# A change to a kernel

A Trainium2 kernel in raw Bass. Each change is traced through the code before it is run; then its result is given, and at the end why.

## The inputs

From the reference program:

~~~python
D_MODEL = 1024
BATCH = 1
SEQ = 128
DEPTH = 2
DEC_BATCH = 1
DEC_SEQ = 256
PAST_LEN = 128
GRID_W = 64
Q_BLOCK = 128
ROPE_BASE = 10000.0
NORM_EPS = 1e-6
DIFF_HEADS = 4
DIFF_QK_DIM = 32
DIFF_V_DIM = 2 * DIFF_QK_DIM
MLA_HEADS = 4
MLA_Q_RANK = 256
MLA_KV_RANK = 128
MLA_NOPE_DIM = 64
MLA_ROPE_DIM = 32
MLA_V_DIM = 64
GQA_HEADS = 8
GQA_KV_HEADS = 2
GQA_HEAD_DIM = 64
GQA_GROUP = GQA_HEADS // GQA_KV_HEADS
MIX_WIDTH = DIFF_HEADS * DIFF_V_DIM + MLA_HEADS * MLA_V_DIM + GQA_HEADS * GQA_HEAD_DIM
IN_SIZES = (DIFF_HEADS * 2 * DIFF_QK_DIM, DIFF_HEADS * 2 * DIFF_QK_DIM, DIFF_HEADS * DIFF_V_DIM,
            MLA_Q_RANK, MLA_KV_RANK, MLA_ROPE_DIM,
            GQA_HEADS * GQA_HEAD_DIM, GQA_KV_HEADS * GQA_HEAD_DIM, GQA_KV_HEADS * GQA_HEAD_DIM)
PEER_HEADS = 8
PEER_N_KEYS = 128
PEER_N_EXPERTS = PEER_N_KEYS * PEER_N_KEYS
PEER_KEY_DIM = 256
PEER_TOPK = 16
PEER_BLOCK = 128
kernel_name = "hybrid_diffusion_peer_trunk_step"
~~~

The reference program's inputs, by name, type and shape:

~~~text
x_prompt: float32 [1, 128, 1024]
x_sample: float32 [1, 256, 1024]
c: float32 [1, 1024]
cache_diff_k: float32 [1, 2, 128, 4, 2, 32]
cache_diff_v: float32 [1, 2, 128, 4, 64]
cache_mla_ckv: float32 [1, 2, 128, 128]
cache_mla_krope: float32 [1, 2, 128, 32]
cache_gqa_k: float32 [1, 2, 128, 2, 64]
cache_gqa_v: float32 [1, 2, 128, 2, 64]
c_ctx: float32 [1024]
w_mod: float32 [2, 1024, 6144]
b_mod: float32 [2, 6144]
w_in: float32 [2, 1024, 1952]
diff_lambda: float32 [2, 4, 32]
diff_subln_g: float32 [2, 64]
mla_q_norm_g: float32 [2, 256]
mla_kv_norm_g: float32 [2, 128]
mla_w_uq: float32 [2, 256, 384]
mla_w_ukv: float32 [2, 128, 512]
gqa_q_norm_g: float32 [2, 64]
gqa_k_norm_g: float32 [2, 64]
w_out: float32 [2, 1024, 1024]
ln1_g: float32 [2, 1024]
ln1_b: float32 [2, 1024]
ln2_g: float32 [2, 1024]
ln2_b: float32 [2, 1024]
peer_wq: float32 [2, 1024, 2048]
peer_keys: float32 [2, 8, 2, 128, 128]
peer_u: float32 [2, 16384, 1024]
peer_v: float32 [2, 16384, 1024]
~~~

## The kernel

This version passes the check below. Parts that the changes do not touch are left out, as marked.

~~~python
import math
from contextlib import ExitStack
import concourse.bass as bass
from concourse import mybir
F32 = mybir.dt.float32
I32 = mybir.dt.int32
U32 = mybir.dt.uint32
ALU = mybir.AluOpType
ACT = mybir.ActivationFunctionType
X = mybir.AxisListType.X
P = 128
D = 1024
KT = D // P
L = 2
PAST = 128
GRID_W = 64
EPS = 1e-6
ALPHA = (2 * L) ** 0.25
N_EXP = 128 * 128
TOPK = 16
R_HEADS = 8
SLOTS = R_HEADS * TOPK
AQ, AK, AV, CQ, CKV, KR, GQ, GK, GV, WIN = 0, 256, 512, 768, 1024, 1152, 1184, 1696, 1824, 1952
CA_K, CA_V, CA_CKV, CA_KR, CA_GK, CA_GV, CA_N = 0, 256, 512, 640, 672, 800, 928
G_Q, G_K, G_SUB, G_KV, G_CQ, G_N = 0, 64, 128, 192, 320, 576
WT = 2048 + 256
IN_T = 8
IN_C = WIN // IN_T
OUT_T = 4
WQ_T = 8
MOD_T = 4
UQ_N = 384
UKV_N = 512
MATS = 20
SCALE = [32 ** -0.5] * 8 + [96 ** -0.5] * 4 + [64 ** -0.5] * 8
RING = 15
WRING = 3
HALF = SLOTS // 2
STRIP = 512
GELU_C = (2 / math.pi) ** 0.5
RROWS = 2
BLOCKS = {"P": (0,), "S": (1, 2)}
KEYS = {"P": 1, "S": 3}
KV = 3840
AREA = KV + 3968
def lambda_init(l):
    return 0.8 - 0.6 * math.exp(-0.3 * l)
COST = {"mod": 2.8, "ln1": (5.5, 2.8), "h_t": 2.5, "win": 6.8, "prep": (1.2, 7, 2.6, 3), "k_t": 2, "q_t": 4, "q_rope": 1.5,
        "qm_t": 1, "cache_t": 2, "kv_mla": 5, "heads": 2, "mix": 1, "wout": 3.6, "ln_x": (2.5, 5.2, 2.5),
        "ln_h": (5.2, 2.5), "route": 1.5, "topk": 4.7, "pick": (4.4, 6.5, 4.4, 6.5), "fin": (1.3, 6.5, 2.5), "idx_t": 1}
def cost_of(x):
    c = COST[x[0]]
    return c[x[4]] if type(c) is tuple else c
PREP_PIECES = {"P": 2, "S": 4}
HEAD_TURNS = 3
WIN_ORDER = (3, 4, 5, 6, 7, 0, 1, 2)
def ln1_steps(l, s, b):
    return [("ln1", l, s, b, 0), ("ln1", l, s, b, 1), ("h_t", l, s, b, 0)]
def win_steps(l, s):
    out = []
    for n in WIN_ORDER:
        out.append(("win", l, s, n, 0))
        if n == 4:
            out += [("prep", l, s, b, 0) for b in BLOCKS[s]]
        if n == 7:
            out += [("prep", l, s, b, i) for b in BLOCKS[s] for i in range(1, max(PREP_PIECES[s] - 1, 2))]
    if s == "S":
        out += [("prep", l, s, b, 3) for b in BLOCKS[s]]
    return out
def key_steps(l, s):
    out = [("k_t", l, s, b, 0) for b in BLOCKS[s]]
    if s == "S":
        out += [("cache_t", l, s, 0, 0)]
    return out + [("kv_mla", l, s, 0, 0)]
def block_steps(l, s, b):
    out = [("q_t", l, s, b, 0), ("q_rope", l, s, b, 0), ("qm_t", l, s, b, 0)]
    out += [("heads", l, s, b, i) for i in range(MATS + HEAD_TURNS)]
    out += [("mix", l, s, b, 0), ("h_t", l, s, b, 1)]
    out += [("wout", l, s, b, n) for n in range(OUT_T)]
    out += [("ln_x", l, s, b, i) for i in range(3)] + [("ln_h", l, s, b, i) for i in range(2)] + [("h_t", l, s, b, 2)]
    for n in range(WQ_T + 1):
        out += [("route", l, s, b, n)]
        if n >= 2:
            out += [("topk", l, s, b, n - 2)]
        if n - 2 == R_HEADS // 2 - 1:
            out += [("pick", l, s, b, i) for i in (0, 1)]
    return out + [("topk", l, s, b, R_HEADS - 1)] + [("pick", l, s, b, i) for i in (2, 3)] + [("idx_t", l, s, b, 0)]
def mod_steps(l, rows_=range(6)):
    return [("mod", l, "", row, c) for row in rows_ for c in range(MOD_T)]
def fill(steps, fillers, after):
    out, todo, due = [], list(fillers), 0
    for x in steps:
        out.append(x)
        due += after.get(x[0], 0)
        out += todo[:int(due)]
        todo, due = todo[int(due):], due % 1
    return out + todo
def weave(l, b, during_u, during_v):
    out = []
    cost, done = sum(cost_of(x) for x in during_u), 0
    u = 0
    def u_to(n):
        nonlocal u
        while u < n:
            at = min(n, u // HALF * HALF + HALF)
            out.append(("u", l, "", b, (u, at - u)))
            u = at
            if u % HALF == 0:
                out.append(("gelu", l, "", b, u // HALF - 1))
    for x in during_u:
        out.append(x)
        done += cost_of(x)
        u_to(int(SLOTS * done / cost))
    u_to(SLOTS)
    cost, done = sum(cost_of(x) for x in during_v), 0
    v = 0
    def v_to(n):
        nonlocal v
        while v < n:
            at = min(n, v // HALF * HALF + HALF)
            if v == HALF:
                out.append(("wdiag", l, "", b, 1))
            out.append(("v", l, "", b, (v, at - v)))
            v = at
    for x in during_v:
        out.append(x)
        done += cost_of(x)
        v_to(int(HALF // 2 * done / cost) * 4)
    v_to(SLOTS)
    return out + [("fin", l, "", b, 0)]
def fin_rest(l, b):
    return [("fin", l, "", b, i) for i in (1, 2)]
def early_mod(x):
    return x[0] == "mod" and x[1] == 0 and x[3] < 5
def plan():
    p, s1, s2 = ln1_steps(0, "P", 0), ln1_steps(0, "S", 1), ln1_steps(0, "S", 2)
    win = win_steps(0, "P")
    first = mod_steps(0, (1,))
    steps = [("cond", 0, "", 0, 0)] + first[:2] + p[:1] + first[2:] + mod_steps(0, (0,)) + p[1:]
    steps += win[:1] + s1[:1] + win[1:2] + s1[1:2] + win[2:5] + s1[2:] + s2[:1] + win[5:6] + s2[1:2] + win[6:9] + s2[2:] + win[9:]
    prompt = key_steps(0, "P") + block_steps(0, "P", 0)
    cut = prompt.index(("pick", 0, "P", 0, 1)) + 1
    steps += fill(prompt[:cut], mod_steps(0, (2, 3, 4)), {"k_t": 1, "q_t": 1, "heads": 0.45})
    def to_mix(l, s, b):
        own = block_steps(l, s, b)
        at = own.index(("wout", l, s, b, 0))
        return own[:at], own[at:]
    sample = win_steps(0, "S")
    turned = [x for x in sample if x[0] == "prep" and x[4] > 1]
    steps += weave(0, 0, prompt[cut:] + mod_steps(0, (5,)) + [x for x in sample if x not in turned],
                   turned + key_steps(0, "S") + block_steps(0, "S", 1))
    early, late = to_mix(0, "S", 2)
    steps += weave(0, 1, fin_rest(0, 0) + early, late + mod_steps(1, (0, 1)))
    steps += weave(0, 2, fin_rest(0, 1) + fill(ln1_steps(1, "P", 0) + win_steps(1, "P"), mod_steps(1, (2, 3)), {"win": 1}),
                   fill(key_steps(1, "P") + block_steps(1, "P", 0), mod_steps(1, (4, 5)),
                        {"k_t": 1, "q_t": 1, "mix": 1, "wout": 1, "ln_x": 1}))
    steps += weave(1, 0, fin_rest(0, 2) + ln1_steps(1, "S", 1) + ln1_steps(1, "S", 2) + win_steps(1, "S"),
                   key_steps(1, "S") + block_steps(1, "S", 1))
    early, late = to_mix(1, "S", 2)
    steps += weave(1, 1, fin_rest(1, 0) + early, late)
    steps += weave(1, 2, fin_rest(1, 1), []) + fin_rest(1, 2)
    return steps
def rows_wanted(x):
    kind, l, s, b, e = x
    st = {"P": 0, "S": 1}.get(s, int(b > 0))
    if kind == "ln1" and b == 2:
        return ()
    return tuple(16 * l + (2 * r + st if r < 6 else 6 + r) for r in
                 {("ln1", 1): (1, 0), ("ln_x", 0): (2,), ("ln_x", 2): (6, 7), ("ln_h", 1): (4, 3),
                  ("fin", 0): (5,), ("fin", 2): (8, 9)}.get((kind, e), ()))
def with_rows(steps):
    def after(i, x):
        kind, l, s, b, e = x
        if kind == "fin":
            return i - 2 if e == 0 else steps.index((kind, l, s, b, 0))
        if kind == "ln1":
            return steps.index((kind, l, s, b, 0)) - 1
        return steps.index({0: ("wout", l, s, b, OUT_T - 2), 2: ("ln_x", l, s, b, 0)}[e] if kind == "ln_x" else
                           ("ln_x", l, s, b, 2))
# ... lines 180 to 189 left out
STEPS = with_rows(plan())
MODS = [x for x in STEPS if x[0] == "mod"]
EARLY = sum(early_mod(x) for x in MODS)
def route_banks(e, mm):
    return (mm + 1, mm) if e == 1 else (mm, mm + (e < WQ_T))
def banks_used(x):
    kind, l, s, i, e = x
    if early_mod(x):
        return 0, 0
    if kind == "heads":
        return int(e < MATS), int(2 <= e < MATS + 2)
    if kind == "route":
        return (e < WQ_T) + (e > 0), 0
    return {"idx_t": (0, 1), "gelu": (0, 1), "cond": (0, 1), "mod": (1, 0), "row": (2, 0), "h_t": (0, 2), "win": (1, 0), "k_t": (0, 2), "q_t": (1, 2), "qm_t": (0, 1),
            "cache_t": (0, 2), "kv_mla": (4 + KEYS.get(s, 0), 0), "wout": (1, 0)}.get(kind, (0, 0))
def walk():
    mm = t = slot = 0
    for x in STEPS:
        yield x, mm, t, slot
        a, b = banks_used(x)
        mm, t = mm + a, t + b
        if x[0] in "uv":
            slot += x[4][1]
GATHERS = [(x[0], (3 * x[1] + x[3]) * SLOTS + x[4][0] + i) for x in STEPS if x[0] in "uv" for i in range(x[4][1])]
def pair(i):
    return i // HALF * HALF + i % 4 * 16 + i % HALF // 4
def load_plan():
    at = list(enumerate(STEPS))
    tiles = []
    for i, (kind, l, s, b, e) in at:
# ... lines 220 to 222 left out
            tiles.append([("win", l, b), i, i])
# ... lines 224 to 228 left out
            tiles.append([("wout", l, e), i, i])
# ... lines 230 to 242 left out
def trunk_program(nc, t_in, t_out):
    with ExitStack() as ctx:
        def sb(name, shape, dt=F32):
            return ctx.enter_context(nc.sbuf_tensor(name, shape, dt))
        def ps(name, shape):
            return ctx.enter_context(nc.psum_tensor(name, shape, F32))
        def sem(name):
            return ctx.enter_context(nc.semaphore(name))
        expert = sb("expert", [P, RING, D])
# ... lines 252 to 254 left out
        hT = sb("hT", [P, KT, 3 * P])
        wide = sb("wide", [P, 4096])
        tok = sb("tok", [P, D])
# ... lines 258 to 260 left out
        ident = sb("ident", [P, P])
# ... lines 262 to 265 left out
        small = sb("small", [P, 64])
        newton = sb("newton", [P, 24])
        neg_max = sb("neg_max", [P, MATS])
        row_sum = sb("row_sum", [P, MATS])
# ... lines 270 to 280 left out
        acts = sb("acts", [P, 2, 2, HALF])
        acts_t = sb("acts_t", [P, P])
        gelu = sb("gelu", [P, 2, HALF])
        strip = sb("strip", [P, 4, STRIP])
        acc = ps("acc", [P, D])
        mmb = [ps(f"mmb{i}", [P, 512]) for i in range(2)]
        trb = [ps(f"trb{i}", [P, 512]) for i in range(2)]
        ob = [ps(f"ob{i}", [P, 512]) for i in range(2)]
        def cut(t, at, shape):
            n = int(math.prod(shape))
            v = t[:, at:at + n]
            if len(shape) == 2:
                v = v.rearrange("p (a b) -> p a b", b=shape[1])
            if len(shape) == 3:
                v = v.rearrange("p (a b c) -> p a b c", b=shape[1], c=shape[2])
            return v
        def proj(b):
            j = max(b - 1, 0)
            return wide[:, j * WIN:(j + 1) * WIN]
        def part(l, b):
            return (3 * l + b) % 2
        def views(first, last, *shapes):
            out, at = [], first
            for shape in shapes:
                out.append(cut(area, at, shape))
                at += int(math.prod(shape))
            assert at <= last, (at, last)
            return out
        kdT, kgT, kmT, ckvT, vm = views(0, KV, (2, 384), (384,), (4, 384), (384,), (3, 256))
        qdT, qgT, qmT, qm, cqT, E, ET, od = views(KV, AREA, (2, P), (4, P), (4, P), (UQ_N,), (2, P), (2, 384), (2, 384),
                                                  (512,))
# ... lines 312 to 328 left out
        mod_added = sem("mod_added")
# ... lines 330 to 334 left out
        t_free = sem("t_free")
# ... lines 336 to 338 left out
        o_free = sem("o_free")
# ... lines 340 to 352 left out
        h_placed = sem("h_placed")
        dot_ready = sem("dot_ready")
# ... lines 355 to 361 left out
        acc_read = sem("acc_read")
        y_ready = sem("y_ready")
        y_stored = sem("y_stored")
        v_seq = sem("v_seq")
        a_seq = sem("a_seq")
        def counter():
            seen = {}
            def count(name, n=1):
                seen[name] = seen.get(name, 0) + n
                return seen[name]
            return count
# ... lines 373 to 376 left out
        def _(sp):
            for dst, src in ((ident[:], t_in["ident"]), (cond_rows, t_in["cond"])):
                sp.dma_start(dst, src).then_inc(cond_in, 16)
            for i, (_, _, ring, n, what) in enumerate(loads):
# ... lines 381 to 397 left out
                if i == 2 * MOD_T - 1:
                    for dst, src in ((gain[:], t_in["gain"].partition_broadcast(P)),
                                     (dlam, t_in["dlam"].partition_broadcast(P)), (rope[:], t_in["rope"]),
                                     (iota[:], t_in["iota"])):
                        sp.dma_start(dst, src).then_inc(const_in, 16)
                if i == 2 * MOD_T + 1:
                    for dst, src in ((x[:, 1, :], t_in["x_sample"][0:P, :]), (x[:, 2, :], t_in["x_sample"][P:2 * P, :])):
                        sp.dma_start(dst, src).then_inc(x_in, 16)
                if ring == "cache":
                    if n > 0:
# ... lines 408 to 411 left out
            for b, dst in ((0, t_out["y_prompt"]), (1, t_out["y_sample"][0:P, :]), (2, t_out["y_sample"][P:2 * P, :])):
                ys += 1
                sp.wait_ge(y_ready, ys)
                sp.dma_start(dst, x[:, b, :]).then_inc(y_stored, 16)
            sp.wait_ge(y_stored, 16 * ys)
        @block.gpsimd
        def _(pool):
# ... lines 419 to 424 left out
            for (kind, l, s, b, e), mm, t, slot in walk():
# ... lines 426 to 430 left out
                for k in range(k0, k0 + n):
# ... lines 432 to 435 left out
                    if kind == "v" and k == 0:
                        pool.wait_ge(t_free, at_idx[l, b] + 1)
                    if g >= RING:
                        was, i = GATHERS[g - RING]
                        pool.wait_ge(dot_ready if was == "u" else slot_done, i + 1)
                    if kind == "u":
                        at = eidx[:, part(l, b), k:k + 1]
# ... lines 443 to 447 left out
        def _(pe):
            n = counter()
            tile = 0
            def mm_bank(u):
                if u >= 2:
                    pe.wait_ge(mm_free, u - 1)
                return mmb[u % 2]
            def t_bank(u):
                if u >= 2:
                    pe.wait_ge(t_free, u - 1)
                return trb[u % 2]
            def weights():
                nonlocal tile
                pe.wait_ge(w_in_slot[tile % WRING], 16 * (tile // WRING + 1))
                tile += 1
                return wt[:, (tile - 1) % WRING, :]
            for (kind, l, s, b, e), mm, t, slot in walk():
                B = BLOCKS.get(s, ())
                NB, KB = len(B), KEYS.get(s, 0)
                K = KB * P
                j = max(b - 1, 0)
                cols = slice(j * P, (j + 1) * P)
                if kind == "cond":
                    pe.wait_ge(cond_in, 32)
                    pe.wait_ge(cond_silu, 1)
                    pe.transpose(t_bank(t)[:, 0:16], cond_rows, ident[0:16, 0:16]).then_inc(t_full, 1)
                if kind == "mod":
                    k = n("mods") - 1
                    early = early_mod((kind, l, s, b, e))
                    if k == 0:
                        pe.wait_ge(t_free, 1)
                    if early and k >= 2:
                        pe.wait_ge(mod_added, k - 1)
                    bank = acc[:, k % 2 * 512:k % 2 * 512 + 256] if early else mm_bank(mm)
                    w = weights()
                    at = 30 - 16 * l - 2 * b
                    for kt in range(KT):
                        q = 32 * (kt % 4)
                        m = pe.matmul(bank[q:q + 32, 0:256], csp[:, kt, at:at + 32], w[:, kt * 256:(kt + 1) * 256],
                                      start=kt < 4, stop=kt >= 4, skip_group_check=True)
                    m.then_inc(mod_full if early else mm_full, 1)
                if kind == "row":
                    pe.wait_ge(mod_added, n("mods", 0))
                    for half in range(2):
                        pe.matmul(mm_bank(mm + half)[:], sel[:, e:e + 1].to_broadcast([P, P]),
                                  mods[:, half * 512:half * 512 + 512], start=True, stop=True).then_inc(mm_full, 1)
                if kind == "h_t":
                    pe.wait_ge(tok_ready, n("tok"))
                    src = tok[:]
                    for half in range(2):
# ... lines 498 to 502 left out
                if kind == "win":
                    if b == WIN_ORDER[0]:
                        pe.wait_ge(t_free, t)
                    bank = mm_bank(mm)
                    w = weights()
# ... lines 508 to 557 left out
                if kind == "cache_t":
# ... lines 559 to 563 left out
                    bank = t_bank(t + 1)
                    pe.transpose(bank[0:96, 0:P], cache[:, CA_KR - 64:CA_GK], ident[:]).then_inc(t_full, 1)
                if kind == "kv_mla":
                    pe.wait_ge(t_free, t)
                    ukv = weights()[:, 0:UKV_N].rearrange("p (h c) -> p h c", h=4)
                    for h in range(4):
# ... lines 570 to 576 left out
                if kind == "heads":
                    if e == 0:
                        pe.wait_ge(mm_free, mm)
                        pe.wait_ge(t_free, t)
                        at_mm, at_t = {}, {}
                    def scores(m, u):
                        bank = mm_bank(u)
                        if m < 8:
                            r = slice(32 * (m % 4), 32 * (m % 4) + 32)
                            q_, k_ = qdT[r, m // 4, :], kdT[r, m // 4, 0:K]
                        elif m < 12:
                            q_, k_ = qmT[0:96, m - 8, :], kmT[0:96, m - 8, 0:K]
                        else:
                            v = (m - 12) // 4
                            r = slice(64 * v, 64 * v + 64)
                            q_, k_ = qgT[r, (m - 12) % 4, :], kgT[r, 0:K]
                        pe.matmul(bank[:, 0:K], q_, k_, start=True, stop=True).then_inc(sc_full, 1)
                        at_mm[m] = u
                    def turns(m, u):
                        bank = t_bank(u)
                        pe.wait_ge(mm_free, at_mm[m] + 1)
                        for kb in range(KB):
                            tr = pe.transpose(bank[:, kb * P:(kb + 1) * P], E[:, m % 2, kb * P:(kb + 1) * P], ident[:])
                        tr.then_inc(t_full, 1)
                        at_t[m] = u
                    def values(m, kb):
                        own = kb < NB
                        src = proj(B[kb]) if own else cache
                        if m < 8:
                            c = (AV if own else CA_V) + 64 * (m // 2)
                        elif m < 12:
                            return vm[:, kb, 64 * (m - 8):64 * (m - 7)]
                        else:
                            c = (GV if own else CA_GV) + 64 * ((m - 12) // 4)
                        return src[:, c:c + 64]
                    def outputs(m):
                        if m % 8 == 0:
                            use = n("obank") - 1
                            if use >= 2:
                                pe.wait_ge(o_free, use - 1)
                        obank = ob[(n("obank", 0) - 1) % 2]
                        pe.wait_ge(t_free, at_t[m] + 1)
                        for kb in range(KB):
                            o = pe.matmul(obank[:, (m % 8) * 64:(m % 8) * 64 + 64],
                                          ET[:, m % 2, kb * P:(kb + 1) * P], values(m, kb),
                                          start=kb == 0, stop=kb == KB - 1)
                        if m % 8 == 7 or m == MATS - 1:
                            o.then_inc(o_full, 1)
                    if e < MATS:
                        scores(e, mm)
                    if 2 <= e < MATS + 2:
                        turns(e - 2, t)
                    if e >= 3:
                        outputs(e - 3)
                if kind == "route":
                    if e == 0:
                        pe.wait_ge(t_free, t)
                        at_wq = {}
                    at_q, at_s = route_banks(e, mm)
                    def queries():
                        bank = mm_bank(at_q)
                        w = weights()
                        for i in range(2):
                            for kt in range(KT):
                                m = pe.matmul(bank[:, i * P:(i + 1) * P], w[:, kt * 256 + i * P:kt * 256 + (i + 1) * P],
                                              hT[:, kt, b * P:(b + 1) * P], start=kt == 0, stop=kt == KT - 1)
                        m.then_inc(mm_full, 1)
                        at_wq[e] = at_q, w
                    def scored():
                        use, w = at_wq[e - 1]
                        bank = mm_bank(at_s)
                        pe.wait_ge(mm_free, use + 1)
                        for i in range(2):
                            m = pe.matmul(bank[:, i * P:(i + 1) * P], qT[:, (e - 1) % 2, i, :],
                                          w[:, 2048 + i * P:2048 + (i + 1) * P], start=True, stop=True)
                        m.then_inc(mm_full, 1)
# ... lines 653 to 661 left out
                    for half in range(2):
                        m = pe.transpose(bank[:, half * P:(half + 1) * P], e1_twice[:, half * P:(half + 1) * P], ident[:])
                    m.then_inc(t_full, 1)
                if kind == "gelu":
                    pe.wait_ge(act_ready, 2 * (3 * l + b) + e + 1)
                    pe.transpose(t_bank(t)[:, 0:P], acts[:, e].rearrange("p i c -> p (i c)"), ident[:]).then_inc(t_full, 1)
                if kind == "u" and e[0] == 0:
                    if 3 * l + b > 0:
                        pe.wait_ge(acc_read, 3 * l + b)
                    for kt in range(KT):
                        pe.transpose(acc[:, kt * P:(kt + 1) * P], hT[:, kt, b * P:(b + 1) * P], ident[:]).then_inc(h_placed, 1)
                if kind == "v":
                    k0, cnt = e
                    for k in range(k0, k0 + cnt, 4):
                        g = slot + k - k0
                        h, c = k // HALF, k % HALF // 4
                        if k == 0:
                            pe.wait_ge(dot_ready, SLOTS * (3 * l + b + 1))
                        if k % HALF == 0:
                            pe.wait_ge(strip_ready, 2 * (3 * l + b) + h + 1)
                        at = 32 * c
                        for i, half in ((0, 0), (1, 0), (0, 1), (2, 0), (1, 1), (3, 0), (2, 1), (3, 1)):
                            cs = slice(half * 512, half * 512 + 512)
                            if half == 0:
# ... lines 686 to 692 left out
        def _(act):
            n = counter()
            def link(ins):
                ins.then_inc(a_seq, 1)
                act.wait_ge(a_seq, n("a_seq"))
            def mm_copy(dst, src_of, u):
                act.wait_ge(mm_full, n("mm_full"))
                act.activation(dst, src_of(mmb[u % 2]), ACT.Copy).then_inc(mm_free, 1)
            def weigh(src):
                for q in range(2):
                    rows_ = slice(HALF * q, HALF * q + HALF)
                    act.activation(strip[rows_, :, q:STRIP:34],
                                   src[rows_, q:P:2].rearrange("p (i c) -> p i c", i=4), ACT.Copy).then_inc(strip_half, 1)
                act.wait_ge(strip_half, n("strip_half", 2))
                act.sem_inc(strip_ready, 1)
            def t_wait(u):
                act.wait_ge(t_full, n("t_full"))
                return trb[u % 2]
            act.wait_ge(cond_in, 32)
            act.activation(cond_e, cond_rows, ACT.Exp, scale=-1.0).then_inc(cond_exp, 1)
            for (kind, l, s, b, e), mm, t, slot in walk():
                B = BLOCKS.get(s, ())
                NB, KB = len(B), KEYS.get(s, 0)
                K = KB * P
                j = max(b - 1, 0)
                cols = slice(j * P, (j + 1) * P)
                if kind == "cond":
                    bank = t_wait(t)
                    act.wait_ge(mods_zero, 2)
                    act.activation(csp[:, :, 30:32], bank[:, 0:16].rearrange("p (s c) -> p c s", s=2), ACT.Copy
                                   ).then_inc(t_free, 1)
                if (kind, l, b, e) == ("h_t", 0, 1, 0):
                    act.wait_ge(lam_dots, 2 * L)
                    act.activation(small[:, 8:8 + 2 * L], small[:, 0:2 * L], ACT.Exp).then_inc(lam_exp, 1)
                if kind == "mod" and early_mod((kind, l, s, b, e)):
                    n("mods")
                elif kind == "mod":
                    n("mm_full")
                    act.wait_ge(mod_added, n("mods"))
                    if mm > 0:
                        act.wait_ge(mm_free, mm)
# ... lines 734 to 740 left out
                if kind == "h_t":
                    for half in range(2):
                        bank = t_wait(t + half)
                        act.activation(hT[:, 4 * half:4 * half + 4, b * P:(b + 1) * P],
                                       bank[:].rearrange("p (a c) -> p a c", a=4), ACT.Copy).then_inc(t_free, 1)
                if kind == "win":
                    if b == WIN_ORDER[0] and s == "S":
# ... lines 748 to 752 left out
                if kind == "k_t":
                    bank = t_wait(t)
                    act.activation(kdT[:, :, cols], bank[:, 0:256].rearrange("p (a c) -> p a c", a=2), ACT.Copy)
                    act.activation(kgT[:, cols], bank[:, 256:384], ACT.Copy)
                    act.activation(ckvT[:, cols], bank[:, 384:512], ACT.Copy).then_inc(t_free, 1)
                    bank = t_wait(t + 1)
                    for h in range(4):
                        m = act.activation(kmT[64:96, h, cols], bank[64:96, 0:P], ACT.Copy)
                    m.then_inc(t_free, 1)
                if kind == "q_t":
                    routed = n("routed", 2) - 2
# ... lines 764 to 792 left out
                    def turned(m, u):
                        bank = t_wait(u)
                        act.activation(ET[:, m % 2, 0:K], bank[:, 0:K], ACT.Copy).then_inc(t_free, 1)
# ... lines 796 to 817 left out
                    def scored():
                        head = n("head") - 1
                        if head >= 2:
                            act.wait_ge(topk_done, head - 1)
                        mm_copy(rs[:, (e - 1) % 2], lambda bk: bk[:, 0:256].rearrange("p (i c) -> p i c", i=2), at_s)
# ... lines 823 to 859 left out
        def _(v):
            n = counter()
            def link(ins):
                ins.then_inc(v_seq, 1)
                v.wait_ge(v_seq, n("v_seq"))
            def inv_sqrt(dst, src, scale):
                w = src.shape[-1]
                link(v.tensor_scalar(newton[:, 0:w], src, scale, EPS, ALU.mult, ALU.add))
                newton_steps(dst)
            def newton_steps(dst):
                w = dst.shape[-1]
                val, t = newton[:, 0:w], newton[:, 12:12 + w]
                link(v.tensor_scalar(t.bitcast(U32), val.bitcast(U32), 1, None, ALU.logical_shift_right))
                link(v.tensor_scalar(dst.bitcast(U32), t.bitcast(U32), -1.0, float(0x5F3759DF), ALU.mult, ALU.add))
                for _ in range(3):
                    link(v.tensor_tensor(t, dst, dst, ALU.mult))
                    link(v.scalar_tensor_tensor(out=t, in0=t, scalar=-0.5, in1=val, op0=ALU.mult, op1=ALU.mult))
                    link(v.scalar_tensor_tensor(out=dst, in0=t, scalar=1.5, in1=dst, op0=ALU.add, op1=ALU.mult))
            def normed(dst, src):
                for c in range(2):
                    link(v.bn_stats(small[:, 16 + 6 * c:22 + 6 * c], src[:, c * 512:(c + 1) * 512]))
                link(v.bn_aggr(small[:, 28:30], small[:, 16:28]))
                inv_sqrt(small[:, 30:31], small[:, 29:30], 1.0)
                link(v.tensor_scalar(dst, src, small[:, 28:29], small[:, 30:31], ALU.subtract, ALU.mult))
            def squares(p, c0, c1, dst):
                link(v.tensor_tensor_reduce(t1[:, 0:c1 - c0], p[:, c0:c1], p[:, c0:c1], 1.0, 0.0,
                                            ALU.mult, ALU.add, dst))
            def rms(p, c0, c1, g0, l, scale):
                link(v.scalar_tensor_tensor(out=p[:, c0:c1], in0=p[:, c0:c1], scalar=scale,
                                            in1=gain[:, l, g0:g0 + c1 - c0], op0=ALU.mult, op1=ALU.mult))
            def head_squares(p, heads):
                w = heads * 64
                link(v.tensor_tensor(t1[:, 0:w], p, p, ALU.mult))
                link(v.tensor_reduce(small[:, 34:34 + heads], t1[:, 0:w].rearrange("p (h d) -> p h d", d=64), X, ALU.add))
            def head_rms(p, heads, gains):
                p3 = p.rearrange("p (h d) -> p h d", d=64)
                link(v.tensor_tensor(p3, p3, small[:, 34:34 + heads].unsqueeze(2).to_broadcast([P, heads, 64]), ALU.mult))
                for h0, h1, g in gains:
                    link(v.tensor_tensor(p3[:, h0:h1], p3[:, h0:h1], g.unsqueeze(1).to_broadcast([P, h1 - h0, 64]),
                                         ALU.mult))
            def rotate(p3, groups, half, table):
                w = 2 * half
                cos, sin = table[:, 0:w], table[:, w:2 * w]
                a = t1[:, 0:groups * w].rearrange("p (g w) -> p g w", w=w)
                c = t2[:, 0:groups * w].rearrange("p (g w) -> p g w", w=w)
                link(v.tensor_tensor(a, p3, cos.unsqueeze(1).to_broadcast([P, groups, w]), ALU.mult))
                link(v.tensor_tensor(c[:, :, 0:half], p3[:, :, half:w],
                                     sin[:, 0:half].unsqueeze(1).to_broadcast([P, groups, half]), ALU.mult))
                link(v.tensor_tensor(c[:, :, half:w], p3[:, :, 0:half],
                                     sin[:, half:w].unsqueeze(1).to_broadcast([P, groups, half]), ALU.mult))
                link(v.tensor_tensor(p3, a, c, ALU.add))
            def row():
                k = n("row") - 1
                v.wait_ge(mm_free, at_row[k] + 2)
                return rows[:, k % RROWS, :]
# ... lines 915 to 931 left out
            def lambdas():
                v.wait_ge(const_in, 16 * N_CONST)
                for l in range(L):
                    for i in range(2):
                        v.tensor_tensor_reduce(t1[:, 64 * l + 32 * i:64 * l + 32 * i + 32],
                                               dlam[:, l, 64 * i:64 * i + 32], dlam[:, l, 64 * i + 32:64 * i + 64], 1.0,
                                               0.0, ALU.mult, ALU.add, small[:, 2 * l + i:2 * l + i + 1]
                                               ).then_inc(lam_dots, 1)
                    link(v.tensor_scalar(gain[:, l, G_SUB:G_KV], gain[:, l, G_SUB:G_KV], 1.0 - lambda_init(l), None,
                                         ALU.mult))
            def lambda_ends():
                v.wait_ge(lam_exp, 1)
                for l in range(L):
                    link(v.tensor_scalar(neglam[:, l:l + 1], small[:, 9 + 2 * l:10 + 2 * l],
                                         small[:, 8 + 2 * l:9 + 2 * l], -lambda_init(l), ALU.subtract, ALU.add))
            full = 0
            for (kind, l, s, b, e), mm, t, slot in walk():
                B = BLOCKS.get(s, ())
                NB, KB = len(B), KEYS.get(s, 0)
                K = KB * P
# ... lines 952 to 971 left out
                if kind == "ln1" and e == 0:
                    v.wait_ge(t_free, t)
                    if l == 0:
                        v.wait_ge(x_in if b > 0 else xp_in, 32 if b > 0 else 16)
                    normed(tok[:], x[:, b, :])
                if kind == "ln1" and e == 1:
                    if b == B[0]:
                        gain_row, shift_row = row(), row()
                    link(v.tensor_tensor(tok[:], tok[:], gain_row, ALU.mult))
                    v.tensor_tensor(tok[:], tok[:], shift_row, ALU.add).then_inc(tok_ready, 1)
                    v.wait_ge(tok_ready, n("tok"))
                    if b == B[-1]:
                        v.sem_inc(rows_used, 2)
# ... lines 985 to 1013 left out
                if kind == "heads":
                    if e == 0:
                        at_mm = {}
                    at_mm[e] = mm
                    m = e - 1
                    if 0 <= m < MATS:
                        v.wait_ge(sc_full, n("sc"))
                        v.tensor_reduce(neg_max[:, m:m + 1], mmb[at_mm[m] % 2][:, 0:K], X, ALU.max, negate=True
                                        ).then_inc(nmax_ready, 1)
                    for m0 in {11: (0,), 19: (8,), 22: (16,)}.get(e, ()):
                        use = n("obank") - 1
                        cnt = min(8, MATS - m0)
                        v.wait_ge(o_full, use + 1)
                        link(v.reciprocal(small[:, 46:46 + cnt], row_sum[:, m0:m0 + cnt]))
                        dst = od if m0 == 0 else tok[:, 64 * (m0 - 4):64 * (m0 - 4 + cnt)]
                        v.tensor_tensor(dst.rearrange("p (h d) -> p h d", d=64),
                                        ob[use % 2][:, 0:64 * cnt].rearrange("p (h d) -> p h d", d=64),
                                        small[:, 46:46 + cnt].unsqueeze(2).to_broadcast([P, cnt, 64]),
                                        ALU.mult).then_inc(o_free, 1)
                        v.wait_ge(o_free, use + 1)
                    diff = tok[:, 0:256]
                    if e == 13:
                        pair = od.rearrange("p (h c d) -> p h c d", c=2, d=64)
                        link(v.scalar_tensor_tensor(out=diff.rearrange("p (h d) -> p h d", d=64), in0=pair[:, :, 1],
# ... lines 1038 to 1099 left out
                if kind == "pick":
# ... lines 1101 to 1104 left out
                    if e == 0 and at_idx_t is not None:
                        v.wait_ge(t_free, at_idx_t + 1)
                    if i == 0:
                        v.tensor_copy(i16f[:, h0:h0 + nh],
# ... lines 1109 to 1138 left out
                if kind == "u":
                    k0, cnt = e
                    if k0 == 0:
                        v.wait_ge(h_placed, KT * (3 * l + b + 1))
                    for k in range(k0, k0 + cnt):
                        g = slot + k - k0
                        r = g % RING
                        v.wait_ge(landed[r], 16 * (g // RING + 1))
                        v.tensor_tensor_reduce(expert[:, r, :], expert[:, r, :], acc[:], 1.0, 0.0,
                                               ALU.mult, ALU.add, dots[:, k:k + 1]).then_inc(dot_ready, 1)
                if kind == "gelu":
                    sl = slice(e * HALF, (e + 1) * HALF)
                    xs, poly, th = dots[:, sl], gelu[:, 0, :], gelu[:, 1, :]
                    v.wait_ge(dot_ready, SLOTS * (3 * l + b) + HALF * (e + 1))
                    link(v.tensor_tensor(poly, xs, xs, ALU.mult))
                    link(v.tensor_scalar(poly, poly, 0.044715 * GELU_C, GELU_C, ALU.mult, ALU.add))
                    v.tensor_tensor(poly, poly, xs, ALU.mult).then_inc(tanh_in, 1)
                    if at_act_t is not None:
                        v.wait_ge(t_free, at_act_t + 1)
                    at_act_t = t
                    v.wait_ge(tanh_out, 2 * (3 * l + b) + e + 1)
# ... lines 1160 to 1165 left out
                if kind == "fin":
                    z = tmp[:, 0:D]
                    if e == 0:
                        r = row()
                        v.wait_ge(slot_done, SLOTS * (3 * l + b + 1))
                        v.tensor_tensor(z, acc[:], r, ALU.mult).then_inc(acc_read, 1)
                        v.wait_ge(acc_read, n("acc"))
                        v.sem_inc(rows_used, 1)
                    if e == 1:
# ... lines 1175 to 1183 left out
N_CONST = 4
_OUTS = (("y_prompt", (P, D)), ("y_sample", (2 * P, D)), ("diff_k", (L, P, 256)), ("diff_v", (L, P, 256)),
         ("mla_ckv", (L, P, 128)), ("mla_krope", (L, P, 32)), ("gqa_k", (L, P, 128)), ("gqa_v", (L, P, 128)))
def _tiled(w, width):
    import numpy as np
    layers, rows, cols = w.shape
    v = w.reshape(layers, rows // P, P, cols // width, width)
    return np.ascontiguousarray(v.transpose(0, 3, 2, 1, 4)).reshape(layers, cols // width, P, rows // P * width)
def _rotary():
    import numpy as np
    f = np.float32
    t = np.arange(2 * P)
    out = []
    for dim in (32, 64):
        n = dim // 4
        inv = f(10000.0) ** (-np.arange(n, dtype=f) / f(n))
        ang = np.concatenate([(t // GRID_W).astype(f)[:, None] * inv, (t % GRID_W).astype(f)[:, None] * inv], axis=-1)
        c, s = np.cos(ang), np.sin(ang)
        out += [c, c, -s, s]
    return np.ascontiguousarray(np.concatenate(out, axis=-1).reshape(2, P, 192).transpose(1, 0, 2), dtype=f)
def kernel(x_prompt, x_sample, c, cache_diff_k, cache_diff_v, cache_mla_ckv, cache_mla_krope,
# ... lines 1205 to 1210 left out
    A = np.asarray
# ... lines 1212 to 1218 left out
    arrays = {
        "ident": np.eye(P, dtype=np.float32),
        "iota": np.tile(np.arange(TOPK, dtype=np.float32), (P, 1)),
# ... lines 1222 to 1241 left out
    t_in = {k: nc.dram_tensor(f"in_{k}", v.shape, F32, kind="ExternalInput").ap() for k, v in arrays.items()}
    t_out = {k: nc.dram_tensor(f"out_{k}", shape, F32, kind="ExternalOutput").ap() for k, shape in _OUTS}
# ... lines 1244 to 1251 left out
~~~

## The check

Each version is built for the chip and then run in the instruction-level simulator with its race detector on. The run must end, and the outputs must be finite and agree with the reference within bounds. A version can fail by a data race, a semaphore race, a deadlock, NaN or inf, wrong values, a read of memory that it has not written, or a refusal by the build. The simulator fills memory that was never written with NaN and refuses most reads of bytes that still belong to an earlier tile.

## Change 1, to the kernel above

~~~diff
--- before.py
+++ after.py
@@ -95,41 +95,37 @@
         out += todo[:int(due)]
         todo, due = todo[int(due):], due % 1
     return out + todo
-def weave(l, b, during_u, during_v):
+LEAD = HALF + 8
+BLEND = "u" * LEAD + ("vvvv" + "uuuu") * ((SLOTS - LEAD) // 4) + "v" * (SLOTS - (SLOTS - LEAD))
+H_BACK = 96
+def weave(l, b, side):
     out = []
-    cost, done = sum(cost_of(x) for x in during_u), 0
-    u = 0
-    def u_to(n):
-        nonlocal u
-        while u < n:
-            at = min(n, u // HALF * HALF + HALF)
-            out.append(("u", l, "", b, (u, at - u)))
-            u = at
-            if u % HALF == 0:
-                out.append(("gelu", l, "", b, u // HALF - 1))
-    for x in during_u:
+    cost, done = sum(cost_of(x) for x in side), 0
+    count = {"u": 0, "v": 0}
+    def gathers_to(n):
+        while sum(count.values()) < n:
+            at = sum(count.values())
+            kind = BLEND[at]
+            k = count[kind]
+            run = len(BLEND[at:n]) - len(BLEND[at:n].lstrip(kind))
+            if kind == "v":
+                run = -(-run // 4) * 4
+                if k == HALF:
+                    out.append(("wdiag", l, "", b, 1))
+            run = min(run, k // HALF * HALF + HALF - k)
+            out.append((kind, l, "", b, (k, run)))
+            count[kind] += run
+            if kind == "u" and count[kind] % HALF == 0:
+                out.append(("gelu", l, "", b, count[kind] // HALF - 1))
+    gathers_to(4)
+    for x in side:
         out.append(x)
         done += cost_of(x)
-        u_to(int(SLOTS * done / cost))
-    u_to(SLOTS)
-    cost, done = sum(cost_of(x) for x in during_v), 0
-    v = 0
-    def v_to(n):
-        nonlocal v
-        while v < n:
-            at = min(n, v // HALF * HALF + HALF)
-            if v == HALF:
-                out.append(("wdiag", l, "", b, 1))
-            out.append(("v", l, "", b, (v, at - v)))
-            v = at
-    for x in during_v:
-        out.append(x)
-        done += cost_of(x)
-        v_to(int(HALF // 2 * done / cost) * 4)
-    v_to(SLOTS)
-    return out + [("fin", l, "", b, 0)]
-def fin_rest(l, b):
-    return [("fin", l, "", b, i) for i in (1, 2)]
+        gathers_to(4 + int((2 * SLOTS - 4) * done / cost))
+    gathers_to(2 * SLOTS)
+    return out
+def fins(l, b):
+    return [("fin", l, "", b, i) for i in range(3)]
 def early_mod(x):
     return x[0] == "mod" and x[1] == 0 and x[3] < 5
 def plan():
@@ -141,24 +137,25 @@
     prompt = key_steps(0, "P") + block_steps(0, "P", 0)
     cut = prompt.index(("pick", 0, "P", 0, 1)) + 1
     steps += fill(prompt[:cut], mod_steps(0, (2, 3, 4)), {"k_t": 1, "q_t": 1, "heads": 0.45})
-    def to_mix(l, s, b):
-        own = block_steps(l, s, b)
-        at = own.index(("wout", l, s, b, 0))
-        return own[:at], own[at:]
-    sample = win_steps(0, "S")
-    turned = [x for x in sample if x[0] == "prep" and x[4] > 1]
-    steps += weave(0, 0, prompt[cut:] + mod_steps(0, (5,)) + [x for x in sample if x not in turned],
-                   turned + key_steps(0, "S") + block_steps(0, "S", 1))
-    early, late = to_mix(0, "S", 2)
-    steps += weave(0, 1, fin_rest(0, 0) + early, late + mod_steps(1, (0, 1)))
-    steps += weave(0, 2, fin_rest(0, 1) + fill(ln1_steps(1, "P", 0) + win_steps(1, "P"), mod_steps(1, (2, 3)), {"win": 1}),
-                   fill(key_steps(1, "P") + block_steps(1, "P", 0), mod_steps(1, (4, 5)),
-                        {"k_t": 1, "q_t": 1, "mix": 1, "wout": 1, "ln_x": 1}))
-    steps += weave(1, 0, fin_rest(0, 2) + ln1_steps(1, "S", 1) + ln1_steps(1, "S", 2) + win_steps(1, "S"),
-                   key_steps(1, "S") + block_steps(1, "S", 1))
-    early, late = to_mix(1, "S", 2)
-    steps += weave(1, 1, fin_rest(1, 0) + early, late)
-    steps += weave(1, 2, fin_rest(1, 1), []) + fin_rest(1, 2)
+    steps += weave(0, 0, prompt[cut:] + mod_steps(0, (5,)) + win_steps(0, "S") + key_steps(0, "S") + block_steps(0, "S", 1))
+    steps += weave(0, 1, fins(0, 0) + block_steps(0, "S", 2) + mod_steps(1, (0, 1)))
+    steps += weave(0, 2, fins(0, 1) + fill(ln1_steps(1, "P", 0) + win_steps(1, "P"), mod_steps(1, (2, 3)), {"win": 1})
+                   + fill(key_steps(1, "P") + block_steps(1, "P", 0), mod_steps(1, (4, 5)),
+                          {"k_t": 1, "q_t": 1, "mix": 1, "wout": 1, "ln_x": 1}))
+    steps += weave(1, 0, fins(0, 2) + ln1_steps(1, "S", 1) + ln1_steps(1, "S", 2) + win_steps(1, "S") + key_steps(1, "S")
+                   + block_steps(1, "S", 1))
+    steps += weave(1, 1, fins(1, 0) + block_steps(1, "S", 2))
+    steps += weave(1, 2, fins(1, 1)) + fins(1, 2)
+    return with_h(steps)
+def with_h(steps):
+    for i in range(3 * L):
+        l, b = divmod(i, 3)
+        at = next(j for j, x in enumerate(steps) if x[0] == "h_t" and x[1] == l and x[3:] == (b, 2))
+        if i > 0:
+            was = divmod(i - 1, 3)
+            at = max(at, next(j for j, x in enumerate(steps) if x[0] == "v" and (x[1], x[3]) == was and x[4][0] >= H_BACK))
+        assert at < steps.index(("u", l, "", b, (0, 4)))
+        steps = steps[:at + 1] + [("h_b", l, "", b, 0)] + steps[at + 1:]
     return steps
 def rows_wanted(x):
     kind, l, s, b, e = x
@@ -284,8 +281,9 @@
         strip = sb("strip", [P, 4, STRIP])
         acc = ps("acc", [P, D])
         mmb = [ps(f"mmb{i}", [P, 512]) for i in range(2)]
-        trb = [ps(f"trb{i}", [P, 512]) for i in range(2)]
-        ob = [ps(f"ob{i}", [P, 512]) for i in range(2)]
+        hb = ps("hb", [P, D])
+        trb = ps("trb", [P, 512])
+        ob = ps("ob", [P, 512])
         def cut(t, at, shape):
             n = int(math.prod(shape))
             v = t[:, at:at + n]
@@ -453,9 +451,9 @@
                     pe.wait_ge(mm_free, u - 1)
                 return mmb[u % 2]
             def t_bank(u):
-                if u >= 2:
-                    pe.wait_ge(t_free, u - 1)
-                return trb[u % 2]
+                if u >= 1:
+                    pe.wait_ge(t_free, u)
+                return trb
             def weights():
                 nonlocal tile
                 pe.wait_ge(w_in_slot[tile % WRING], 16 * (tile // WRING + 1))
@@ -610,17 +608,17 @@
                             c = (GV if own else CA_GV) + 64 * ((m - 12) // 4)
                         return src[:, c:c + 64]
                     def outputs(m):
-                        if m % 8 == 0:
-                            use = n("obank") - 1
+                        if m % 4 == 0:
+                            use = n("quad") - 1
                             if use >= 2:
                                 pe.wait_ge(o_free, use - 1)
-                        obank = ob[(n("obank", 0) - 1) % 2]
                         pe.wait_ge(t_free, at_t[m] + 1)
                         for kb in range(KB):
-                            o = pe.matmul(obank[:, (m % 8) * 64:(m % 8) * 64 + 64],
+                            at = (n("quad", 0) - 1) % 2 * 256 + m % 4 * 64
+                            o = pe.matmul(ob[:, at:at + 64],
                                           ET[:, m % 2, kb * P:(kb + 1) * P], values(m, kb),
                                           start=kb == 0, stop=kb == KB - 1)
-                        if m % 8 == 7 or m == MATS - 1:
+                        if m % 4 == 3:
                             o.then_inc(o_full, 1)
                     if e < MATS:
                         scores(e, mm)
@@ -665,18 +663,20 @@
                 if kind == "gelu":
                     pe.wait_ge(act_ready, 2 * (3 * l + b) + e + 1)
                     pe.transpose(t_bank(t)[:, 0:P], acts[:, e].rearrange("p i c -> p (i c)"), ident[:]).then_inc(t_full, 1)
-                if kind == "u" and e[0] == 0:
+                if kind == "h_b":
                     if 3 * l + b > 0:
-                        pe.wait_ge(acc_read, 3 * l + b)
+                        pe.wait_ge(dot_ready, SLOTS * (3 * l + b))
                     for kt in range(KT):
-                        pe.transpose(acc[:, kt * P:(kt + 1) * P], hT[:, kt, b * P:(b + 1) * P], ident[:]).then_inc(h_placed, 1)
+                        pe.transpose(hb[:, kt * P:(kt + 1) * P], hT[:, kt, b * P:(b + 1) * P], ident[:]).then_inc(h_placed, 1)
                 if kind == "v":
                     k0, cnt = e
                     for k in range(k0, k0 + cnt, 4):
                         g = slot + k - k0
                         h, c = k // HALF, k % HALF // 4
-                        if k == 0:
-                            pe.wait_ge(dot_ready, SLOTS * (3 * l + b + 1))
+                        if k == 0 and 3 * l + b > 0:
+                            pe.wait_ge(acc_read, 3 * l + b)
+                        if k == 0 and 3 * l + b == 0:
+                            pe.wait_ge(mod_added, EARLY)
                         if k % HALF == 0:
                             pe.wait_ge(strip_ready, 2 * (3 * l + b) + h + 1)
                         at = 32 * c
@@ -707,7 +707,7 @@
                 act.sem_inc(strip_ready, 1)
             def t_wait(u):
                 act.wait_ge(t_full, n("t_full"))
-                return trb[u % 2]
+                return trb
             act.wait_ge(cond_in, 32)
             act.activation(cond_e, cond_rows, ACT.Exp, scale=-1.0).then_inc(cond_exp, 1)
             for (kind, l, s, b, e), mm, t, slot in walk():
@@ -1020,15 +1020,15 @@
                         v.wait_ge(sc_full, n("sc"))
                         v.tensor_reduce(neg_max[:, m:m + 1], mmb[at_mm[m] % 2][:, 0:K], X, ALU.max, negate=True
                                         ).then_inc(nmax_ready, 1)
-                    for m0 in {11: (0,), 19: (8,), 22: (16,)}.get(e, ()):
-                        use = n("obank") - 1
-                        cnt = min(8, MATS - m0)
+                    m0 = {7: 0, 11: 4, 15: 8, 19: 12, 22: 16}.get(e)
+                    if m0 is not None:
+                        use = n("quad") - 1
                         v.wait_ge(o_full, use + 1)
-                        link(v.reciprocal(small[:, 46:46 + cnt], row_sum[:, m0:m0 + cnt]))
-                        dst = od if m0 == 0 else tok[:, 64 * (m0 - 4):64 * (m0 - 4 + cnt)]
+                        link(v.reciprocal(small[:, 46:50], row_sum[:, m0:m0 + 4]))
+                        dst = od[:, 64 * m0:64 * m0 + 256] if m0 < 8 else tok[:, 64 * (m0 - 4):64 * m0]
                         v.tensor_tensor(dst.rearrange("p (h d) -> p h d", d=64),
-                                        ob[use % 2][:, 0:64 * cnt].rearrange("p (h d) -> p h d", d=64),
-                                        small[:, 46:46 + cnt].unsqueeze(2).to_broadcast([P, cnt, 64]),
+                                        ob[:, use % 2 * 256:use % 2 * 256 + 256].rearrange("p (h d) -> p h d", d=64),
+                                        small[:, 46:50].unsqueeze(2).to_broadcast([P, 4, 64]),
                                         ALU.mult).then_inc(o_free, 1)
                         v.wait_ge(o_free, use + 1)
                     diff = tok[:, 0:256]
@@ -1144,7 +1144,7 @@
                         g = slot + k - k0
                         r = g % RING
                         v.wait_ge(landed[r], 16 * (g // RING + 1))
-                        v.tensor_tensor_reduce(expert[:, r, :], expert[:, r, :], acc[:], 1.0, 0.0,
+                        v.tensor_tensor_reduce(expert[:, r, :], expert[:, r, :], hb[:], 1.0, 0.0,
                                                ALU.mult, ALU.add, dots[:, k:k + 1]).then_inc(dot_ready, 1)
                 if kind == "gelu":
                     sl = slice(e * HALF, (e + 1) * HALF)
~~~

### Trace

1. Hunks in order.
- `weave` is rewritten: one side list, `BLEND` of u and v gathers, `LEAD` = 72, `fins` in place of `fin_rest`.
- `plan`: new call lists. `with_h` inserts an `h_b` step per block.
- PSUM: `trb` and `ob` shrink from two banks to one each, and `hb` (two banks) is new.
- PE `t_bank`: waits `t_free` ≥ u and returns the one bank.
- PE `outputs`: quads of four heads, in the two 256-column halves of `ob`.
- PE `h_b`: transposes `hT` into `hb` and increments `h_placed`. The `v` step now waits `acc_read` or `mod_added`.
- ACT `t_wait`: returns the one bank.
- DVE `heads`: drains a quad at e = 7, 11, 15, 19, 22.
- DVE `u`: reads `hb` instead of `acc`.

2. Does `BLEND` add up? u: 72 + 14·4 = 128. v: 14·4 + 72 = 128. The first v comes at position 72, after u = 64 has emitted `gelu` 0. u reaches 128 with v at 56, so `gelu` 1 comes before `wdiag` 1 at v = 64. Runs of v round up to multiples of 4 and are cut at 64 and 128. The counts hold.

3. Can weave (0,0) ask for experts that are not yet picked? The side starts with `prompt[cut:]`: three `route` (4.5), four `topk` (18.8), picks 2 and 3 (10.9) and `idx_t` (1), about 35. The whole side costs about 304. At `idx_t` the target is 4 + int(252·35.2/304), near 33. That is below 64, where the second half of the heads is first needed, and below 72, where v starts. No cycle arises here.

4. PSUM space: `acc` 2, `mmb` 2, `hb` 2, `trb` 1, `ob` 1 make 8 banks of 2 KiB. It fits exactly.

5. `t_bank` with one bank: use u waits for u frees, so use 1 waits until use 0 has been copied out. In `heads`, `turns(m, t)` waits for the copy of the previous turn, which ACT makes on its own order. The printed `cache_t` asks for its second bank after the first. Lines inside `k_t` and `q_t` on PE are left out, so nothing is claimed of them.

6. `acc` and `hb`. Early mods write `acc`; the first v waits `mod_added` ≥ `EARLY`. Later blocks' v waits `acc_read` ≥ 3l+b, raised by `fin` 0, which stands near the start of the next weave and before its v. `hb` is overwritten only after `dot_ready` ≥ 128·i, that is, after all reads of the previous block's `hb`. DVE waits `h_placed` ≥ 8(i+1) before reading. The write-after-read side of `hb` is closed.

7. Who writes the bytes that `h_b` reads? Its operand is `hT[:, kt, b * P:(b + 1) * P]` for kt 0..7. ACT writes them in `h_t`: `act.activation(hT[:, 4 * half:4 * half + 4, ...` with `.then_inc(t_free, 1)`. In the old plan the transposes into `acc` stood at the first `u`, after the block's `route` steps, and `route` e = 0 has `pe.wait_ge(t_free, t)`. What orders them now?

For i = 0, `with_h` takes `at` as the index of `("h_t", 0, "P", 0, 2)`; the `if i > 0` raise does not apply. `h_b` therefore stands directly after `h_t` and before `route` 0. On PE, `h_b` has one wait, under `if 3 * l + b > 0:`, which is false for block 0. It issues its eight transposes with no wait at all.

Take t as the bank use of that `h_t`. PE writes half 0 into use t, then half 1 into use t+1. Asking for t+1 requires `t_free` ≥ t+1, so half 0 has been copied into `hT[:, 0:4]`. Half 1's copy, which raises `t_free` to t+2, is awaited by no printed line before `h_b`. ACT begins it only after `t_full` from PE's last `h_t` transpose. Transposes kt 4..7 of `h_b` read `hT[:, 4:8, 0:128]`, the very columns that copy writes.

8. Could another line close this? The PE part of `h_t` is partly left out (five lines). The printed consumers `win` and `route` each wait `t_free` ≥ t for themselves, which is the order a reader of `hT` needs. A `row` step inserted by `with_rows` would wait on `mod_added` and `mm_free`, not on this copy. The engines have their own instruction streams and synchronise only through semaphores, as the Trainium skill's architecture page states. So a read and a write of the same SBUF bytes are unordered. The bytes held earlier activations, so the stale read is finite; the race is the first symptom. For i > 0, `at` is at least the v step with k ≥ 96, usually after `route`; block 0 already suffices.

9. Is the single `ob` bank safe, with quads in columns 0:256 and 256:512? Quad 0 (m = 0..3) ends at PE e = 6 with `o_full`. DVE at e = 7 waits `o_full` ≥ 1 and reads `ob[:, 0:256]`. PE at e = 7 runs `outputs(4)`: use 1, and the `use >= 2` guard is false, so no `o_free` wait. It writes columns 256:320 of the same bank on the same partitions.

Is there an indirect order? `outputs(4)` needs the turn of m = 4, whose exp needs DVE's maximum at e = 5. Before it, `turns(5)` needs the maximum taken at e = 6. `outputs(5)` at e = 8 follows `turns(6)`, needing only the maximum that DVE takes at the start of its e = 7, before the quad read. Only `outputs(6)`, behind `turns(7)` and DVE's e = 8, is ordered after the read. So the matmuls for m = 4 and 5 may overlap the read. The Trainium skill's PSUM page says that a TensorE write and a VectorE read in one bank and quadrant at once collide even at disjoint columns, and asks for semaphores by bank. The old code used two banks. This is a second unordered pair.

10. Remaining `heads` details: `start` clears the whole bank's bits, but each m closes its kb loop before the next opens, so accumulation holds. Quad drains at 7, 11, 15, 19, 22 follow the `o_full` of e = 6, 10, 14, 18, 22; `od[:, 0:512]` and `tok[:, 256:1024]` are covered.

11. Weighing. `ob` bank overlap is met first in program order, in the first `heads` run. The `h_b` read of `hT` in block 0 lacks any ordering and is plain same-byte conflict between PE and ACT. Both belong to the same class. The forecast is a data race.

Verdict before the run: it fails with a data race (chance of passing: 4 in 100).

### Result

The version failed with a data race.

~~~text
PsumBankConflict: PSUM bank conflict (core 0): DVE READ(ob) and the earlier PE WRITE(ob) both use PSUM bank 7, partitions 0-31, and nothing orders them: the earlier instruction is PE instruction #244 and engine DVE is only synchronized with PE instructions through #241.
Prior Instruction I-6904 :  PE Matmult wait:S[t_free]>=17 out=[dt.float32@ob_set+256:[[512, 128], [1, 64]]] in=[dt.float32@wide_set+640:[[4096, 128], [1, 64]], dt.float32@area_set+6528:[[7808, 128], [1, 128]]] start_tensor_calc=True stop_tensor_calc=True tile_size=(128, 128) tile_position=(0, 0) 
Current Instruction I-15049 : DVE TensorTensor wait:S[v_seq]>=87 out=[dt.float32@area_set+7296:[[7808, 128], [1, 256]]] in=[dt.float32@ob_set:[[512, 128], [1, 256]], dt.float32@small_set+46:[[64, 128], [1, 4], [0, 64]]] op=AluOpType.mult  update:S[o_free]++1
~~~

## Trying a fix

Step 9 found this fault: `DVE READ(ob)` is quad 0's multiply, and the unordered `PE WRITE(ob)` at `ob_set+256`, PE #244, is `outputs(4)` in bank 7. PE must await every earlier quad's `o_free`. Step 7's unawaited `hT` copy before `h_b` needs a `t_free` wait too.

~~~diff
--- before.py
+++ after.py
@@ -611,6 +611,6 @@
                         if m % 4 == 0:
                             use = n("quad") - 1
-                            if use >= 2:
-                                pe.wait_ge(o_free, use - 1)
+                            if use >= 1:
+                                pe.wait_ge(o_free, use)
                         pe.wait_ge(t_free, at_t[m] + 1)
                         for kb in range(KB):
@@ -665,4 +665,5 @@
                     pe.transpose(t_bank(t)[:, 0:P], acts[:, e].rearrange("p i c -> p (i c)"), ident[:]).then_inc(t_full, 1)
                 if kind == "h_b":
+                    pe.wait_ge(t_free, t)
                     if 3 * l + b > 0:
                         pe.wait_ge(dot_ready, SLOTS * (3 * l + b))
~~~

At e = 7, 11, 15 and 19 the next quad waits for the drain that DVE makes in the same step, which needs only scores and outputs issued earlier, so no cycle arises. `t_free` ≥ t covers both `h_t` copies, as at `route`. No bank is added. The main risk is in left-out code around the interleaved u and v gathers, whose reuse of `strip` or `acts_t` the first error may have hidden; a pass is still the likelier result. Chance of passing: 70 in 100.

The patched version passed the check.

The run confirms the bank waits and finds no deadlock, and neither `strip` nor `acts_t` showed a fault (not run on a chip). The patch cures both pairs and keeps the quads, giving up the overlap of the next quad's first outputs with the drain. The `h_b` wait was not tested alone; for later blocks it may also await copies that `h_b` does not read. The risk named in the forecast rested on left-out code.

## Why change 1 failed

The deciding rule is order by bank: a TensorE write and a VectorE read in the same bank and 32-partition quadrant need an order between them even at disjoint columns, as the Trainium skill's PSUM page says. In the old kernel `ob[use % 2]` gave neighbouring groups different banks, so waiting only for the use before last was enough.

The second fault falls under the rule that a read of SBUF bytes which another engine writes must be ordered after that write by a semaphore, directly or through a chain of waits. In the old kernel the wait in `route` e = 0 supplied it.

On a chip, accesses that overlap raise `PSUM_COLLISION` and mostly corrupt the read, by the same page. Not run.

The trace in hindsight. The forecast was right: step 9 named exactly the message's pair, and step 11 rightly put it first in program order. Recounted, one phrase is too broad: step 7 puts the old transposes "after the block's `route` steps", but for block 0 the first `u` followed only `route` 0 to 6, with 7 and 8 after it. The `route` e = 0 that carries the wait did come before, so the argument stands.

Steps 7 and 8 named a second fault, the unwaited `h_b` read of `hT` in block 0. The failing run stopped before it could show, and the patched version mends it together with the first, so no run shows it alone. Step 8 rested partly on the left-out PE lines of `h_t`, and its "usually after `route`" for later blocks was not worked out. Step 9 leans on the left-out exp on ACT. Step 5 left PE's `k_t` and `q_t` open; the pass shows no fault there in the simulator.

To carry over. When a change packs two alternating PSUM buffers into one bank, recheck every wait that allowed two uses in flight: a TensorE write to one half and a VectorE read of the other on the same 32-partition quadrant need an order between them, even though their columns are disjoint.
